# A change to a kernel

A Trainium2 kernel in Tile. Each change is traced through the code before it is run; then its result is given, and at the end why.

## The inputs

From the reference program:

~~~python
D_MODEL = 1024
BATCH = 1
SEQ = 512
DEPTH = 1
CHUNK = 64
CONV_WIDTH = D_MODEL // 2
CONV_GROUPS = 8
CONV_K = 3
ATTN_HEADS = 8
HEAD_DIM = 64
ATTN_WIDTH = ATTN_HEADS * HEAD_DIM
N_BRANCH = 2
Q_BLOCK = 128
FFN_HIDDEN = 2816
FFN_CONV_K = 3
EPS = 1e-6
IN_SPLITS = (CONV_WIDTH, CONV_WIDTH, CONV_WIDTH, ATTN_WIDTH, ATTN_WIDTH, ATTN_WIDTH, ATTN_HEADS, N_BRANCH * D_MODEL)
IN_WIDTH = sum(IN_SPLITS)
kernel_name = "hybrid_gated_conv_fox_convffn"
_drawn_inputs = setup_inputs
def setup_inputs(seed: int = 0) -> dict:
    key = jax.random.key(seed)
    ks = jax.random.split(key, 16)
    f32 = jnp.float32
    L = DEPTH
    x = jax.random.normal(ks[0], (BATCH, SEQ, D_MODEL), f32)
    norm_mix_g = 1.0 + 0.02 * jax.random.normal(ks[1], (L, D_MODEL), f32)
    w_in = jax.random.normal(ks[2], (L, D_MODEL, IN_WIDTH), f32) * D_MODEL ** -0.5
    b_f = 2.0 + 0.5 * jax.random.normal(ks[3], (L, ATTN_HEADS), f32)
    b_gate = 0.02 * jax.random.normal(ks[4], (L, N_BRANCH * D_MODEL), f32)
    conv_mix_w = jax.random.normal(ks[5], (L, CONV_K, CONV_WIDTH), f32) * CONV_K ** -0.5
    w_out_conv = jax.random.normal(ks[6], (L, CONV_WIDTH, D_MODEL), f32) * CONV_WIDTH ** -0.5
    w_out_attn = jax.random.normal(ks[7], (L, ATTN_WIDTH, D_MODEL), f32) * ATTN_WIDTH ** -0.5
    w_o = jax.random.normal(ks[8], (L, D_MODEL, D_MODEL), f32) * D_MODEL ** -0.5
    norm_ffn_g = 1.0 + 0.02 * jax.random.normal(ks[9], (L, D_MODEL), f32)
    w_up = jax.random.normal(ks[10], (L, D_MODEL, 2 * FFN_HIDDEN), f32) * D_MODEL ** -0.5
    conv_ffn_w = jax.random.normal(ks[11], (L, FFN_CONV_K, 2 * FFN_HIDDEN), f32) * FFN_CONV_K ** -0.5
    w_down = jax.random.normal(ks[12], (L, FFN_HIDDEN, D_MODEL), f32) * FFN_HIDDEN ** -0.5
    norm_f_g = 1.0 + 0.02 * jax.random.normal(ks[13], (D_MODEL,), f32)
    return {"x": x, "norm_mix_g": norm_mix_g, "w_in": w_in, "b_f": b_f, "b_gate": b_gate,
            "conv_mix_w": conv_mix_w, "w_out_conv": w_out_conv, "w_out_attn": w_out_attn,
            "w_o": w_o, "norm_ffn_g": norm_ffn_g, "w_up": w_up, "conv_ffn_w": conv_ffn_w,
            "w_down": w_down, "norm_f_g": norm_f_g}
def setup_inputs(seed=0):
    import zlib
    import numpy as np
    out = dict(_drawn_inputs(seed))
    spreads = {}
    factors = {'norm_mix_g': 2.673, 'b_gate': 8.0, 'norm_ffn_g': 11.562, 'norm_f_g': 7.506}
    for name, (base, spread) in spreads.items():
        noise = np.random.default_rng([zlib.crc32(name.encode()), seed]).standard_normal(out[name].shape)
        drawn = base * np.exp(spread * noise) if base else spread * noise
        out[name] = __import__('jax').numpy.asarray(drawn.astype(out[name].dtype))
    for name, factor in factors.items():
        out[name] = (out[name] * factor).astype(out[name].dtype)
    return out
~~~

## The kernel

This version passes the check below.

~~~python
from contextlib import ExitStack
import concourse.bass as bass
import concourse.tile as tile
from concourse import mybir
from concourse.masks import make_identity
from concourse._compat import with_exitstack
F32 = mybir.dt.float32
F32R = mybir.dt.float32r
AF = mybir.ActivationFunctionType
ALU = mybir.AluOpType
P = 128
D = 1024
S = 512
KB = D // P
NT = S // P
H = 8
HD = 64
CW = 512
FFN = 2816
NP = FFN // P
EPS = 1e-6
PIN = True
NWARM = 10
NPP = 4
NCT = 5
POOL_OUT = (1, 3, 5)
BIG = 1e30
G1, G2, GF, BG, CM, CF, BF = 0, 8, 16, 24, 40, 52, 184
ME, MO = 185, 186
NV = 187
VW = 4 * HD + H
WC = 2 * (S + H)
@with_exitstack
def block_kernel(ctx, tc, xT, vecs, wv, win, wmix, wo, wup, wdn, outT):
    nc = tc.nc
    PSUM = bass.MemoryType.PSUM
    cp = ctx.enter_context(tc.tile_pool(name="cp", bufs=1))
    wp = ctx.enter_context(tc.tile_pool(name="wp", bufs=2))
    ps = ctx.enter_context(tc.tile_pool(name="ps", bufs=1, space=PSUM))
    def keep(ins):
        return tc.keep_in_program_order(ins) if PIN else ins
    def bank(i, name):
        return ps.tile([P, S], F32, tag=f"b{i}", name=name)
    def ring(*ids):
        st = [0]
        def f(name):
            st[0] += 1
            return bank(ids[(st[0] - 1) % len(ids)], name)
        return f
    vec = cp.tile([P, NV], F32, tag="vec", name="vec")
    nc.gpsimd.dma_start(vec, vecs)
    def col(i):
        return vec[:, i : i + 1]
    ident = cp.tile([P, P], F32, tag="ident", name="ident")
    make_identity(nc, ident)
    ones = cp.tile([P, P], F32, tag="ones", name="ones")
    nc.vector.memset(ones, 1.0)
    strip = cp.tile([P, S], F32, tag="strip", name="strip")
    nc.gpsimd.memset(strip, 0.0)
    nc.gpsimd.affine_select(
        out=strip[:, 3 * P :],
        in_=strip[:, 3 * P :],
        compare_op=ALU.is_ge,
        fill=BIG,
        base=0,
        pattern=[[-1, P]],
        channel_multiplier=1,
    )
    tbl = cp.tile([P, 1], F32, tag="tbl", name="tbl")
    nc.scalar.activation(tbl, ones[:, :1], AF.Exp)
    warm = bank(7, "warm")
    for i in range(NWARM):
        keep(nc.tensor.matmul(warm[:, :P], ones, ones, start=True, stop=True))
    def chunk(src, name, ncol=D, dve=False):
        raw = wp.tile([P, WC], F32, tag="raw", name=f"raw_{name}", bufs=3)[:, :ncol]
        nc.sync.dma_start(raw, src)
        hi = wp.tile([P, WC], F32R, tag="whi", name=f"whi_{name}", bufs=2)[:, :ncol]
        lo = wp.tile([P, WC], F32R, tag="wlo", name=f"wlo_{name}", bufs=2)[:, :ncol]
        if dve:
            nc.vector.tensor_copy(hi, raw)
        else:
            nc.scalar.activation(hi, raw, AF.Copy)
        nc.vector.tensor_sub(lo, raw, hi.bitcast(F32))
        return hi, lo
    def mm3(out, wh, wl, xh, xl, start, stop):
        keep(nc.tensor.matmul(out, wh, xh, start=start, stop=False))
        keep(nc.tensor.matmul(out, wl, xh, start=False, stop=False))
        keep(nc.tensor.matmul(out, wh, xl, start=False, stop=stop))
    ex = cp.tile([P, NT], F32, tag="ex", name="ex")
    nc.gpsimd.memset(ex, -0.5)
    def rstd_col(sums, n, bc, name):
        pc = bank(bc, f"pc_{name}")
        for i, sq in enumerate(sums):
            for t in range(n):
                keep(nc.tensor.matmul(
                    pc[:, t : t + 1], sq[:, t * P : (t + 1) * P], ones[:, 0:1],
                    start=i == 0 and t == 0, stop=i == len(sums) - 1 and t == n - 1,
                ))
        ms = cp.tile([P, NT], F32, tag="ms", name=f"ms_{name}", bufs=2)
        nc.vector.tensor_scalar(ms[:, :n], pc[:, :n], 1.0 / D, EPS, op0=ALU.mult, op1=ALU.add)
        rc = cp.tile([P, NT], F32, tag="rc", name=f"rc_{name}", bufs=2)
        nc.gpsimd.tensor_tensor(rc[:, :n], ms[:, :n], ex[:, :n], op=ALU.pow)
        dg = cp.tile([P, NT, P], F32, tag="dg", name=f"dg_{name}")
        for t in range(n):
            nc.vector.tensor_scalar_mul(dg[:, t, :], ident, rc[:, t : t + 1])
        return rc, dg
    def rstd_bc(dg, n, bb, name):
        pb = bank(bb, f"pb_{name}")
        keep(nc.tensor.matmul(
            pb[:, : n * P], ones, dg.rearrange("p a b -> p (a b)")[:, : n * P], start=True, stop=True
        ))
        return pb
    def rstd_sb(pb, name):
        rb = cp.tile([P, S], F32, tag="rb", name=f"rb_{name}")
        nc.scalar.activation(rb, pb, AF.Copy)
        return rb
    ab = ExitStack()
    abp = ab.enter_context(tc.tile_pool(name="abp", bufs=1))
    xgh = abp.tile([P, KB, S], F32R, tag="xgh", name="xgh")
    xgl = abp.tile([P, KB, S], F32R, tag="xgl", name="xgl")
    oth = abp.tile([P, 4, S], F32R, tag="oth", name="oth")
    otl = abp.tile([P, 4, S], F32R, tag="otl", name="otl")
    ych = abp.tile([P, 4, S], F32R, tag="ych", name="ych")
    ycl = abp.tile([P, 4, S], F32R, tag="ycl", name="ycl")
    at = ExitStack()
    ap = at.enter_context(tc.tile_pool(name="ap", bufs=1, side="right"))
    def ct(name):
        return ap.tile([P, S], F32, tag="ct", name=name, bufs=NCT)
    vh = ap.tile([P, NT, 4, 3, HD], F32R, tag="vh", name="vh")
    vl = ap.tile([P, NT, 4, 3, HD], F32R, tag="vl", name="vl")
    for t in (vh, vl):
        nc.gpsimd.memset(t.bitcast(F32)[:, :, :, 1, :], 0.0)
    ssq = cp.tile([P, S], F32, tag="ssq", name="ssq1")
    pa = [bank(t, f"pa{t}") for t in range(NT)]
    pb_ = [bank(4 + t, f"pb{t}") for t in range(NT // 2)]
    pb = [pb_[t // 2][:, (t % 2) * 4 * HD : (t % 2 + 1) * 4 * HD] for t in range(NT)]
    xs2 = None
    for kb in range(KB):
        if kb % 2 == 0:
            xs2 = ap.tile([P, 2, S], F32, tag="qt" if kb < 4 else "ka", name=f"xs{kb}", bufs=2)
        xs = xs2[:, kb % 2, :]
        nc.sync.dma_start(xs, xT[:, kb, :])
        wh, wl = chunk(wv[kb], f"v{kb}", S + H, kb == 0)
        nc.scalar.activation(xgh[:, kb, :], xs, AF.Copy, scale=col(G1 + kb))
        nc.vector.scalar_tensor_tensor(
            xgl[:, kb, :], xs, col(G1 + kb), xgh.bitcast(F32)[:, kb, :], op0=ALU.mult, op1=ALU.subtract
        )
        if kb == 0:
            nc.scalar.activation(ssq, xs, AF.Square)
        else:
            sq = ap.tile([P, S], F32, tag="pp", name=f"sq{kb}", bufs=NPP)
            nc.scalar.activation(sq, xs, AF.Square)
            nc.gpsimd.tensor_add(ssq, ssq, sq)
        for t in range(NT):
            ts = slice(t * P, (t + 1) * P)
            xh, xl = xgh[:, kb, ts], xgl[:, kb, ts]
            mm3(pa[t][:, :VW], xh, xl, wh[:, :VW], wl[:, :VW], kb == 0, kb == KB - 1)
            mm3(pb[t], xh, xl, wh[:, VW:], wl[:, VW:], kb == 0 and t % 2 == 0, kb == KB - 1 and t % 2 == 1)
            if (kb, t) == (KB - 1, 0):
                rc1, dg1 = rstd_col([ssq], NT, 6, "n1")
    def proj(idx, name, evac, bank):
        st = {}
        def half(i):
            if i == 0:
                st["w"] = chunk(win[idx], name)
                st["p"] = bank(f"p_{name}")
            wh, wl = st["w"]
            for kb in range(4 * i, 4 * i + 4):
                ks = slice(kb * P, (kb + 1) * P)
                mm3(st["p"], wh[:, ks], wl[:, ks], xgh[:, kb, :], xgl[:, kb, :], kb == 0, kb == KB - 1)
            if i == 1:
                evac(st["p"])
        return [lambda: half(0), lambda: half(1)]
    QB = [ap.tile([P, 2, S], F32R, tag=f"qb{i}", name=f"qb{i}") for i in range(2)]
    KBt = [ap.tile([P, 2, S], F32R, tag=f"kb{i}", name=f"kb{i}") for i in range(2)]
    for t in (*QB, *KBt):
        nc.gpsimd.memset(t.bitcast(F32)[HD : HD + 4, :, :], 1.0)
    QT, KA = {}, {}
    def mv(dst, src):
        nc.sync.dma_start(dst.bitcast(F32), src.bitcast(F32))
    def put_f(dst, f0):
        mv(dst, fr[f0 : f0 + H + 1 : H, :])
    def evac_qk(pr, isq, late=None):
        def f(p):
            nm = f"{'q' if isq else 'k'}{pr}"
            t = ct(f"t_{nm}")
            if isq:
                nc.vector.scalar_tensor_tensor(t, p, -(HD ** -0.5), rb1, op0=ALU.mult, op1=ALU.mult)
            else:
                nc.vector.tensor_mul(t, p, rb1)
            hi = ap.tile([P, S], F32R, tag="qkh", name=f"h_{nm}", bufs=1)
            lo = ap.tile([P, S], F32R, tag="qkl", name=f"l_{nm}", bufs=1)
            nc.scalar.activation(hi, t, AF.Copy)
            nc.vector.tensor_sub(lo, t, hi.bitcast(F32))
            a = ap.tile([P, 2, S], F32R, tag="qt" if isq else "ka", name=f"a_{nm}", bufs=2)
            b = (QB if isq else KBt)[pr % 2]
            (QT if isq else KA)[pr] = a
            for e in range(2):
                hs = slice(e * HD, (e + 1) * HD)
                mv(a[:HD, e, :], hi[hs, :])
                mv(a[HD:, e, :], (lo if isq else hi)[hs, :])
                mv(b[:HD, e, :], (hi if isq else lo)[hs, :])
                h = 2 * pr + e
                f0 = h + (2 * H if isq else 0)
                r = HD + (0 if isq else 2)
                aux = (b[r : r + 2, e, :], f0)
                if late is None:
                    put_f(*aux)
                else:
                    late.append(aux)
        return f
    def taps(u, z, w):
        nc.scalar.activation(u, z, AF.Copy, scale=col(w + 2))
        nc.vector.scalar_tensor_tensor(
            u[:, 1:], z[:, : S - 1], col(w + 1), u[:, 1:], op0=ALU.mult, op1=ALU.add
        )
        nc.vector.scalar_tensor_tensor(
            u[:, 2:], z[:, : S - 2], col(w), u[:, 2:], op0=ALU.mult, op1=ALU.add
        )
    cst = {}
    def evac_cc(i):
        def f(p):
            cst[i] = ct(f"cc{i}")
            nc.vector.tensor_mul(cst[i], p, rb1)
        return f
    def evac_cin(i):
        def f(p):
            z, u = ct(f"z{i}"), ct(f"u{i}")
            nc.vector.tensor_mul(z, p, rb1)
            nc.gpsimd.tensor_mul(z, z, cst[i])
            taps(u, z, CM + 3 * i)
            cst[i] = u
        return f
    def evac_cb(i):
        def f(p):
            y = ct(f"y{i}")
            nc.vector.tensor_mul(y, p, rb1)
            nc.gpsimd.tensor_mul(y, y, cst[i])
            nc.scalar.activation(ych[:, i, :], y, AF.Copy)
            nc.vector.tensor_sub(ycl[:, i, :], y, ych.bitcast(F32)[:, i, :])
        return f
    PT, PA = {}, {}
    def scores(pr, e, qb):
        n = (qb + 1) * P
        nn = max(n, 256)
        qs = slice(qb * P, (qb + 1) * P)
        s = bank_s(f"s{pr}{e}{qb}")
        keep(nc.tensor.matmul(s[:, :nn], QT[pr][:, e, qs], KA[pr][:, e, :nn], start=True, stop=False))
        keep(nc.tensor.matmul(
            s[:, :nn], QB[pr % 2][: HD + 4, e, qs], KBt[pr % 2][: HD + 4, e, :nn], start=False, stop=True
        ))
        m = ap.tile([P, 4], F32, tag="m", name=f"m{pr}{e}{qb}", bufs=6)
        nc.vector.tensor_tensor_reduce(
            s[:, :n], s[:, :n], strip[:, S - n :], 1.0, 3.0e38, ALU.add, ALU.min, m[:, 0:1]
        )
        pt = ap.tile([P, S], F32, tag="pp", name=f"pp{pr}{e}{qb}", bufs=NPP)
        nc.scalar.activation(
            pt[:, :n], s[:, :n], AF.Exp, scale=-1.0, bias=m[:, 0:1], accum_out=m[:, 1:2]
        )
        nc.vector.reciprocal(m[:, 2:3], m[:, 1:2])
        nc.gpsimd.tensor_scalar(pt[:, :n], pt[:, :n], m[:, 2:3], 0.0, op0=ALU.mult, op1=ALU.add)
        PA[pr, e, qb] = pt
    def transp(pr, e, qb):
        n = (qb + 1) * P
        half, r = qb // 2, qb % 2
        if r == 0:
            PT[pr, e, half] = [
                ap.tile([P, 2 * half + 2, 2 * P], F32R, tag=f"pt{x}{half}", name=f"pt{x}{pr}{e}{half}", bufs=2) for x in "hl"
            ]
        th, tl = PT[pr, e, half]
        pt = PA.pop((pr, e, qb))
        tp = bank_t(f"tp{pr}{e}{qb}")
        for kb in range(qb + 1):
            ks = slice(kb * P, (kb + 1) * P)
            keep(nc.tensor.transpose(tp[:, ks], pt[:, ks], ident))
        rs = slice(r * P, (r + 1) * P)
        src = tp[:, :n].rearrange("p (a b) -> p a b", b=P)
        nc.scalar.activation(th[:, : qb + 1, rs], src, AF.Copy)
        nc.vector.tensor_sub(tl[:, : qb + 1, rs], src, th.bitcast(F32)[:, : qb + 1, rs])
    def attend(pr, half):
        o = bank(7, f"o{pr}{half}")
        nk = 2 * half + 2
        for e in range(2):
            th, tl = PT.pop((pr, e, half))
            for kb in range(nk):
                cs = slice(P, 2 * P) if kb == nk - 1 else slice(0, 2 * P)
                wh = vh[:, kb, pr, e : e + 2, :].rearrange("p a b -> p (a b)")
                wl = vl[:, kb, pr, e : e + 2, :].rearrange("p a b -> p (a b)")
                mm3(
                    o[:, cs], wh, wl, th[:, kb, cs], tl[:, kb, cs],
                    e == 0 and kb == 0, e == 1 and kb == nk - 1,
                )
        hs = slice(half * 2 * P, (half + 1) * 2 * P)
        nc.scalar.activation(oth[:, pr, hs], o[:, : 2 * P], AF.Copy)
        nc.vector.tensor_sub(otl[:, pr, hs], o[:, : 2 * P], oth.bitcast(F32)[:, pr, hs])
    def run_all(fs):
        for f in fs:
            f()
    fr = ap.tile([4 * H, S], F32R, tag="fr", name="fr")
    zn = ap.tile([P, NT, 4, H], F32, tag="zn", name="zn")
    for t in range(NT):
        src = pa[t][:, 4 * HD : VW].unsqueeze(1).to_broadcast([P, 4, H])
        nc.vector.tensor_scalar_mul(zn[:, t], src, rc1[:, t : t + 1])
    def forget():
        n = 4 * H
        bf, me, mo = vec[:n, BF : BF + 1], vec[:n, ME : ME + 1], vec[:n, MO : MO + 1]
        z, e, o = ct("fz")[:n, :], ct("fe")[:n, :], ct("fo")[:n, :]
        nc.scalar.activation(e, pz[:n, :], AF.Abs, bias=bf)
        nc.scalar.activation(e, e, AF.Exp, scale=-1.0)
        nc.scalar.activation(e, e, AF.Ln, bias=1.0)
        nc.vector.tensor_scalar(z, pz[:n, :], bf, 0.0, op0=ALU.add, op1=ALU.min)
        nc.vector.tensor_sub(z, z, e)
        nc.gpsimd.memset(o, 1.0)
        nc.vector.tensor_tensor_scan(e, o, z, 0.0, op0=ALU.mult, op1=ALU.add)
        hi = ap.tile([n, S], F32R, tag="ct", name="fh", bufs=NCT)
        nc.scalar.activation(hi, e, AF.Copy)
        nc.vector.tensor_sub(e, e, hi.bitcast(F32))
        nc.vector.tensor_scalar_mul(e, e, mo)
        nc.vector.scalar_tensor_tensor(fr, hi.bitcast(F32), me, e, op0=ALU.mult, op1=ALU.add)
    for t in range(NT):
        for g, (p, w) in enumerate(((pa[t], 4 * HD), (pb[t], 4 * HD))):
            src = p[:, :w].rearrange("p (a b c) -> p a b c", a=2, b=2)
            for e in range(2):
                pr = slice(2 * g, 2 * g + 2)
                nc.scalar.activation(vh[:, t, pr, 2 * e, :], src[:, :, e, :], AF.Copy, scale=rc1[:, t : t + 1])
                nc.vector.scalar_tensor_tensor(
                    vl[:, t, pr, 2 * e, :], src[:, :, e, :], rc1[:, t : t + 1],
                    vh.bitcast(F32)[:, t, pr, 2 * e, :], op0=ALU.mult, op1=ALU.subtract,
                )
    aux0 = []
    f0, f1 = proj(12, "q0", evac_qk(0, True, aux0), ring(7))
    f0()
    rb1 = rstd_sb(rstd_bc(dg1, NT, 6, "n1"), "n1")
    f1()
    run_all(proj(16, "k0", evac_qk(0, False, aux0), ring(6)))
    pz = bank(7, "pz")
    for t in range(NT):
        keep(nc.tensor.transpose(
            pz[: 4 * H, t * P : (t + 1) * P], zn[:, t].rearrange("p a b -> p (a b)"), ident
        ))
    forget()
    for a in aux0:
        put_f(*a)
    run_all(proj(13, "q1", evac_qk(1, True), ring(0)))
    run_all(proj(17, "k1", evac_qk(1, False), ring(1)))
    acc, bank_s, bank_t = ring(0, 1, 2), ring(3, 4), ring(5, 6)
    def conv(i):
        return (
            proj(4 + i, f"cc{i}", evac_cc(i), acc)
            + proj(8 + i, f"cin{i}", evac_cin(i), acc)
            + proj(i, f"cb{i}", evac_cb(i), acc)
        )
    def qk(pr):
        return proj(12 + pr, f"q{pr}", evac_qk(pr, True), acc) + proj(16 + pr, f"k{pr}", evac_qk(pr, False), acc)
    fill = conv(0) + qk(2) + conv(1) + qk(3) + conv(2) + conv(3)
    units = [(pr, e, qb) for pr in range(4) for hf in range(2) for qb in (2 * hf, 2 * hf + 1) for e in range(2)]
    LT, LA = 3, 5
    for i in range(max(len(units) + LA, len(fill))):
        if i < len(units):
            scores(*units[i])
        if i < len(fill):
            fill[i]()
        if 0 <= i - LT < len(units):
            transp(*units[i - LT])
        if 0 <= i - LA < len(units):
            pr, e, qb = units[i - LA]
            if e == 1 and qb % 2 == 1:
                attend(pr, qb // 2)
    at.close()
    acc = ring(*range(8))
    xp = ctx.enter_context(tc.tile_pool(name="xp", bufs=1, side="right"))
    x1 = xp.tile([P, KB, S], F32, tag="x1", name="x1")
    x1h = xp.tile([P, KB, S], F32R, tag="x1h", name="x1h")
    x1l = xp.tile([P, KB, S], F32R, tag="x1l", name="x1l")
    mg = ExitStack()
    mp = mg.enter_context(tc.tile_pool(name="mp", bufs=1))
    mh = mp.tile([P, KB, S], F32R, tag="mh", name="mh")
    ml = mp.tile([P, KB, S], F32R, tag="ml", name="ml")
    def mt(name):
        return mp.tile([P, S], F32, tag="mt", name=name, bufs=6)
    def evac_gate(idx, dst):
        def f(p):
            g = mt(f"g{idx}")
            nc.vector.tensor_mul(g, p, rb1)
            nc.scalar.activation(g, g, AF.Sigmoid, bias=col(BG + idx))
            dst.append(g)
        return f
    for j in range(KB):
        gs = []
        run_all(proj(20 + j, f"ga{j}", evac_gate(j, gs), acc))
        run_all(proj(28 + j, f"gb{j}", evac_gate(8 + j, gs), acc))
        wh, wl = chunk(wmix[j], f"mix{j}")
        yc, ya = acc(f"yc{j}"), acc(f"ya{j}")
        for pp, hh, ll, o in ((yc, ych, ycl, 0), (ya, oth, otl, 4)):
            for k in range(4):
                ks = slice((o + k) * P, (o + k + 1) * P)
                mm3(pp, wh[:, ks], wl[:, ks], hh[:, k, :], ll[:, k, :], k == 0, k == 3)
        a, b = gs
        nc.vector.tensor_mul(a, a, yc)
        nc.vector.tensor_mul(b, b, ya)
        nc.gpsimd.tensor_add(a, a, b)
        nc.scalar.activation(mh[:, j, :], a, AF.Copy)
        nc.vector.tensor_sub(ml[:, j, :], a, mh.bitcast(F32)[:, j, :])
    ssq2 = cp.tile([P, S], F32, tag="ssq", name="ssq2", bufs=1)
    def square_into(ssq, x, first, pool, name):
        if first:
            nc.scalar.activation(ssq, x, AF.Square)
        else:
            sq = pool.tile([P, S], F32, tag="sq", name=name, bufs=2)
            nc.scalar.activation(sq, x, AF.Square)
            nc.gpsimd.tensor_add(ssq, ssq, sq)
    def lead(srcs, names, xh, xl, mid=None, late=None):
        w = [chunk(s, n) for s, n in zip(srcs, names)]
        p = [acc(f"p_{n}") for n in names]
        def part(i, kbs):
            for kb in kbs:
                ks = slice(kb * P, (kb + 1) * P)
                mm3(p[i], w[i][0][:, ks], w[i][1][:, ks], xh[:, kb, :], xl[:, kb, :], kb == 0, kb == KB - 1)
        part(0, range(KB - 1))
        if mid is not None:
            mid()
        part(1, range(4))
        part(0, (KB - 1,))
        part(1, range(4, KB))
        if late is not None:
            late()
        return p
    def block(src, name, xh, xl):
        wh, wl = chunk(src, name)
        q = acc(f"p_{name}")
        for kb in range(KB):
            ks = slice(kb * P, (kb + 1) * P)
            mm3(q, wh[:, ks], wl[:, ks], xh[:, kb, :], xl[:, kb, :], kb == 0, kb == KB - 1)
        return q
    po = None
    for j in range(KB):
        if j == 0:
            po = lead([wo[0], wo[1]], ["wo0", "wo1"], mh, ml)
        p = po[j] if j < 2 else block(wo[j], f"wo{j}", mh, ml)
        xr = mt(f"xr{j}")
        nc.sync.dma_start(xr, xT[:, j, :])
        nc.vector.tensor_add(x1[:, j, :], p, xr)
        nc.scalar.activation(x1h[:, j, :], x1[:, j, :], AF.Copy, scale=col(G2 + j))
        nc.vector.scalar_tensor_tensor(
            x1l[:, j, :], x1[:, j, :], col(G2 + j), x1h.bitcast(F32)[:, j, :],
            op0=ALU.mult, op1=ALU.subtract,
        )
        square_into(ssq2, x1[:, j, :], j == 0, mp, f"sq2_{j}")
    mg.close()
    ab.close()
    fp = ctx.enter_context(tc.tile_pool(name="fp", bufs=1))
    gh = fp.tile([P, NP, S], F32R, tag="gh", name="gh")
    gl = fp.tile([P, NP, S], F32R, tag="gl", name="gl")
    rb2 = None
    for j in range(NP):
        uu = []
        if j == 0:
            nrm = {}
            def mid():
                nrm["c"] = rstd_col([ssq2], NT, 6, "n2")
            def late():
                nrm["b"] = rstd_sb(rstd_bc(nrm["c"][1], NT, 7, "n2"), "n2")
            pu = lead([wup[0], wup[1]], ["up00", "up01"], x1h, x1l, mid, late)
            rb2 = nrm["b"]
        for s_ in range(2):
            p = pu[s_] if j == 0 else block(wup[2 * j + s_], f"up{j}{s_}", x1h, x1l)
            z = fp.tile([P, S], F32, tag="fz", name=f"fz{j}{s_}", bufs=3)
            nc.vector.tensor_mul(z, p, rb2)
            u = fp.tile([P, S], F32, tag="fu", name=f"fu{j}{s_}", bufs=4)
            taps(u, z, CF + 3 * (2 * j + s_))
            uu.append(u)
        a, b = uu
        nc.scalar.activation(a, a, AF.Silu)
        nc.gpsimd.tensor_mul(a, a, b)
        nc.scalar.activation(gh[:, j, :], a, AF.Copy)
        nc.vector.tensor_sub(gl[:, j, :], a, gh.bitcast(F32)[:, j, :])
    ssq3 = cp.tile([P, S], F32, tag="ssq", name="ssq3")
    def down(j, c):
        k0 = 8 * c
        nk = min(8, NP - k0)
        wh, wl = chunk(wdn[j, :, k0 * P : (k0 + nk) * P], f"dn{j}{c}", nk * P)
        def f(p, ts):
            for k in range(nk):
                ks = slice(k * P, (k + 1) * P)
                kb = k0 + k
                mm3(p, wh[:, ks], wl[:, ks], gh[:, kb, ts], gl[:, kb, ts], kb == 0, kb == NP - 1)
        return f
    full = slice(0, S)
    for j in range(KB - 1):
        p = bank(j % 4, f"pd{j}")
        for c in range(3):
            down(j, c)(p, full)
        nc.vector.tensor_add(x1[:, j, :], p, x1[:, j, :])
        square_into(ssq3, x1[:, j, :], j == 0, fp, f"sq3_{j}")
        nc.scalar.activation(x1[:, j, :], x1[:, j, :], AF.Copy, scale=col(GF + j))
    j = KB - 1
    halves = [slice(0, S // 2), slice(S // 2, S)]
    ph = [bank(3, "pdA")[:, : S // 2], bank(4, "pdB")[:, : S // 2]]
    def finish(i):
        hs = halves[i]
        x7 = x1[:, j, hs]
        nc.vector.tensor_add(x7, ph[i], x7)
        sq = fp.tile([P, S], F32, tag="sq", name=f"sq3_7{i}", bufs=2)[:, : S // 2]
        nc.scalar.activation(sq, x7, AF.Square)
        _, dg = rstd_col([ssq3[:, hs], sq], 2, 5 + i, f"n3{i}")
        pb = rstd_bc(dg, 2, 0 + i, f"n3{i}")[:, : S // 2]
        nc.scalar.activation(x7, x7, AF.Copy, scale=col(GF + j))
        rb = fp.tile([P, S // 2], F32, tag="rb3", name=f"rb3{i}")
        nc.scalar.activation(rb, pb, AF.Copy)
        for g in range(4):
            for m in (2 * g, 2 * g + 1):
                if m in POOL_OUT:
                    nc.gpsimd.tensor_mul(x1[:, m, hs], x1[:, m, hs], rb)
                else:
                    nc.vector.tensor_mul(x1[:, m, hs], x1[:, m, hs], pb)
            eng = nc.sync if g % 2 == 0 else nc.scalar
            eng.dma_start(outT[:, 2 * g : 2 * g + 2, hs], x1[:, 2 * g : 2 * g + 2, hs])
    d0 = down(j, 0)
    for i in range(2):
        d0(ph[i], halves[i])
    d12 = [down(j, c) for c in (1, 2)]
    for i in range(2):
        for d in d12:
            d(ph[i], halves[i])
        finish(i)
_INS = ["xT", "vecs", "wv", "win", "wmix", "wo", "wup", "wdn"]
_OUTS = [((P, KB, S), "float32")]
def _layout(i):
    import numpy as np
    i = {k: np.asarray(v) for k, v in i.items()}
    f = np.float32
    def cols(v):
        return v.reshape(-1, P).T
    def taps(w):
        return w.reshape(3, -1, P).transpose(2, 1, 0)
    def blocks(w):
        k, n = w.shape
        return w.reshape(k // P, P, n // P, P).transpose(2, 1, 0, 3).reshape(n // P, P, k)
    x = i["x"][0]
    wi = i["w_in"][0]
    vecs = np.zeros((P, NV), f)
    vecs[:, G1 : G1 + 8] = cols(i["norm_mix_g"][0])
    vecs[:, G2 : G2 + 8] = cols(i["norm_ffn_g"][0])
    vecs[:, GF : GF + 8] = cols(i["norm_f_g"])
    vecs[:, BG : BG + 16] = cols(i["b_gate"][0])
    vecs[:, CM : CM + 12] = taps(i["conv_mix_w"][0]).reshape(P, 12)
    cf = taps(i["conv_ffn_w"][0])
    cf = np.stack([cf[:, :NP], cf[:, NP:]], axis=2)
    vecs[:, CF : CF + 132] = cf.reshape(P, 132)
    for g, (me, mo) in enumerate(((1, 0), (0, 1), (-1, 0), (0, -1))):
        vecs[g * H : (g + 1) * H, BF] = i["b_f"][0]
        vecs[g * H : (g + 1) * H, ME] = me
        vecs[g * H : (g + 1) * H, MO] = mo
    wqk = wi[:, 3 * CW : 3 * CW + 2 * S]
    wvv = wi[:, 3 * CW + 2 * S : 3 * CW + 3 * S]
    o = 3 * CW + 3 * S
    wf = wi[:, o : o + H]
    win = np.concatenate([blocks(wi[:, : 3 * CW]), blocks(wqk), blocks(wi[:, o + H :])])
    wv = np.concatenate([wvv[:, : 4 * HD], wf, wvv[:, 4 * HD :]], axis=1).reshape(KB, P, S + H)
    wmix = np.concatenate([i["w_out_conv"][0], i["w_out_attn"][0]], axis=0)
    wup = blocks(i["w_up"][0])
    wup = np.stack([wup[:NP], wup[NP:]], axis=1).reshape(2 * NP, P, D)
    return {
        "xT": x.T.reshape(KB, P, S).transpose(1, 0, 2),
        "vecs": vecs,
        "wv": wv,
        "win": win,
        "wmix": blocks(wmix),
        "wo": blocks(i["w_o"][0]),
        "wup": wup,
        "wdn": blocks(i["w_down"][0]),
    }
def kernel(**inputs):
    import numpy as _np
    import concourse.bacc as _bacc
    import concourse.tile as _tile
    from concourse import mybir as _mybir
    from concourse.bass_utils import run_bass_kernel_spmd as _run
    laid = _layout(inputs)
    nc = _bacc.Bacc("TRN2", target_bir_lowering=False, num_devices=1)
    arrays, args = {}, []
    for name in _INS:
        a = _np.ascontiguousarray(laid[name])
        arrays[f"in_{name}_dram"] = a
        args.append(nc.dram_tensor(f"in_{name}_dram", a.shape, _mybir.dt.from_np(a.dtype), kind="ExternalInput").ap())
    for i, (shape, dtype) in enumerate(_OUTS):
        dt = _mybir.dt.from_np(_np.dtype(dtype))
        args.append(nc.dram_tensor(f"out_{i}_dram", shape, dt, kind="ExternalOutput").ap())
    with _tile.TileContext(nc) as tc:
        block_kernel(tc, *args)
    r = _run(nc, [arrays], core_ids=[0])
    got = r.results[0]["out_0_dram"]
    return _np.ascontiguousarray(got.transpose(1, 0, 2).reshape(D, S).T).reshape(1, S, D)
~~~

## The check

Each version is built for the chip and then run in the instruction-level simulator with its race detector on. The run must end, and the outputs must be finite and agree with the reference within bounds. A version can fail by a data race, a semaphore race, a deadlock, NaN or inf, wrong values, a read of memory that it has not written, or a refusal by the build. The simulator fills memory that was never written with NaN and refuses most reads of bytes that still belong to an earlier tile. Tile gives a tile its slot at its first write; tiles of one tag take their slots in the order in which the code first writes them, while other ready work may be reordered; a deadlock over slots is found when the kernel is built.

## Change 1, to the kernel above

~~~diff
--- before.py
+++ after.py
@@ -23,7 +23,6 @@
 NWARM = 10
 NPP = 4
 NCT = 5
-POOL_OUT = (1, 3, 5)
 BIG = 1e30
 G1, G2, GF, BG, CM, CF, BF = 0, 8, 16, 24, 40, 52, 184
 ME, MO = 185, 186
@@ -71,12 +70,12 @@
     warm = bank(7, "warm")
     for i in range(NWARM):
         keep(nc.tensor.matmul(warm[:, :P], ones, ones, start=True, stop=True))
-    def chunk(src, name, ncol=D, dve=False):
+    def chunk(src, name, ncol=D, first=False):
         raw = wp.tile([P, WC], F32, tag="raw", name=f"raw_{name}", bufs=3)[:, :ncol]
-        nc.sync.dma_start(raw, src)
+        (nc.scalar if first else nc.sync).dma_start(raw, src)
         hi = wp.tile([P, WC], F32R, tag="whi", name=f"whi_{name}", bufs=2)[:, :ncol]
         lo = wp.tile([P, WC], F32R, tag="wlo", name=f"wlo_{name}", bufs=2)[:, :ncol]
-        if dve:
+        if first:
             nc.vector.tensor_copy(hi, raw)
         else:
             nc.scalar.activation(hi, raw, AF.Copy)
@@ -151,13 +150,23 @@
             sq = ap.tile([P, S], F32, tag="pp", name=f"sq{kb}", bufs=NPP)
             nc.scalar.activation(sq, xs, AF.Square)
             nc.gpsimd.tensor_add(ssq, ssq, sq)
-        for t in range(NT):
-            ts = slice(t * P, (t + 1) * P)
-            xh, xl = xgh[:, kb, ts], xgl[:, kb, ts]
-            mm3(pa[t][:, :VW], xh, xl, wh[:, :VW], wl[:, :VW], kb == 0, kb == KB - 1)
-            mm3(pb[t], xh, xl, wh[:, VW:], wl[:, VW:], kb == 0 and t % 2 == 0, kb == KB - 1 and t % 2 == 1)
-            if (kb, t) == (KB - 1, 0):
-                rc1, dg1 = rstd_col([ssq], NT, 6, "n1")
+        def vmm(t, x, w, start, stop):
+            xt = x[:, kb, t * P : (t + 1) * P]
+            keep(nc.tensor.matmul(pa[t][:, :VW], xt, w[:, :VW], start=start, stop=stop))
+            keep(nc.tensor.matmul(
+                pb[t], xt, w[:, VW:], start=start and t % 2 == 0, stop=stop and t % 2 == 1
+            ))
+        trio = ((xgh, wh), (xgh, wl), (xgl, wh))
+        if kb == 0:
+            for i, (x, w) in enumerate(trio):
+                for t in range(NT):
+                    vmm(t, x, w, i == 0, False)
+        else:
+            for t in range(NT):
+                for i, (x, w) in enumerate(trio):
+                    vmm(t, x, w, False, kb == KB - 1 and i == 2)
+                if (kb, t) == (KB - 1, 0):
+                    rc1, dg1 = rstd_col([ssq], NT, 6, "n1")
     def proj(idx, name, evac, bank):
         st = {}
         def half(i):
@@ -317,28 +326,36 @@
         nc.vector.tensor_sub(e, e, hi.bitcast(F32))
         nc.vector.tensor_scalar_mul(e, e, mo)
         nc.vector.scalar_tensor_tensor(fr, hi.bitcast(F32), me, e, op0=ALU.mult, op1=ALU.add)
+    def evac_v(g, t):
+        p = (pa, pb)[g][t]
+        src = p[:, : 4 * HD].rearrange("p (a b c) -> p a b c", a=2, b=2)
+        pr = slice(2 * g, 2 * g + 2)
+        for e in range(2):
+            nc.scalar.activation(vh[:, t, pr, 2 * e, :], src[:, :, e, :], AF.Copy, scale=rc1[:, t : t + 1])
+            nc.vector.scalar_tensor_tensor(
+                vl[:, t, pr, 2 * e, :], src[:, :, e, :], rc1[:, t : t + 1],
+                vh.bitcast(F32)[:, t, pr, 2 * e, :], op0=ALU.mult, op1=ALU.subtract,
+            )
+    for t in (0, 1):
+        evac_v(1, t)
     for t in range(NT):
-        for g, (p, w) in enumerate(((pa[t], 4 * HD), (pb[t], 4 * HD))):
-            src = p[:, :w].rearrange("p (a b c) -> p a b c", a=2, b=2)
-            for e in range(2):
-                pr = slice(2 * g, 2 * g + 2)
-                nc.scalar.activation(vh[:, t, pr, 2 * e, :], src[:, :, e, :], AF.Copy, scale=rc1[:, t : t + 1])
-                nc.vector.scalar_tensor_tensor(
-                    vl[:, t, pr, 2 * e, :], src[:, :, e, :], rc1[:, t : t + 1],
-                    vh.bitcast(F32)[:, t, pr, 2 * e, :], op0=ALU.mult, op1=ALU.subtract,
-                )
+        evac_v(0, t)
+    for t in (2, 3):
+        evac_v(1, t)
     aux0 = []
     f0, f1 = proj(12, "q0", evac_qk(0, True, aux0), ring(7))
     f0()
     rb1 = rstd_sb(rstd_bc(dg1, NT, 6, "n1"), "n1")
     f1()
-    run_all(proj(16, "k0", evac_qk(0, False, aux0), ring(6)))
-    pz = bank(7, "pz")
+    f0, f1 = proj(16, "k0", evac_qk(0, False, aux0), ring(6))
+    pz = bank(4, "pz")
     for t in range(NT):
         keep(nc.tensor.transpose(
             pz[: 4 * H, t * P : (t + 1) * P], zn[:, t].rearrange("p a b -> p (a b)"), ident
         ))
+    f0()
     forget()
+    f1()
     for a in aux0:
         put_f(*a)
     run_all(proj(13, "q1", evac_qk(1, True), ring(0)))
@@ -355,19 +372,23 @@
     fill = conv(0) + qk(2) + conv(1) + qk(3) + conv(2) + conv(3)
     units = [(pr, e, qb) for pr in range(4) for hf in range(2) for qb in (2 * hf, 2 * hf + 1) for e in range(2)]
     LT, LA = 3, 5
-    for i in range(max(len(units) + LA, len(fill))):
-        if i < len(units):
+    gp = []
+    fill += proj(20, "ga0", gp.append, acc) + proj(28, "gb0", gp.append, acc)
+    n = len(units)
+    for i in range(n + LA):
+        if i < n:
             scores(*units[i])
-        if i < len(fill):
-            fill[i]()
-        if 0 <= i - LT < len(units):
+        take = 1 if i < n + LA - 1 else len(fill)
+        for _ in range(min(take, len(fill))):
+            fill.pop(0)()
+        if 0 <= i - LT < n:
             transp(*units[i - LT])
-        if 0 <= i - LA < len(units):
+        if 0 <= i - LA < n:
             pr, e, qb = units[i - LA]
             if e == 1 and qb % 2 == 1:
                 attend(pr, qb // 2)
     at.close()
-    acc = ring(*range(8))
+    acc = ring(3, 4, 5, 6, 0, 1, 2, 7)
     xp = ctx.enter_context(tc.tile_pool(name="xp", bufs=1, side="right"))
     x1 = xp.tile([P, KB, S], F32, tag="x1", name="x1")
     x1h = xp.tile([P, KB, S], F32R, tag="x1h", name="x1h")
@@ -387,8 +408,12 @@
         return f
     for j in range(KB):
         gs = []
-        run_all(proj(20 + j, f"ga{j}", evac_gate(j, gs), acc))
-        run_all(proj(28 + j, f"gb{j}", evac_gate(8 + j, gs), acc))
+        if j == 0:
+            evac_gate(0, gs)(gp[0])
+            evac_gate(8, gs)(gp[1])
+        else:
+            run_all(proj(20 + j, f"ga{j}", evac_gate(j, gs), acc))
+            run_all(proj(28 + j, f"gb{j}", evac_gate(8 + j, gs), acc))
         wh, wl = chunk(wmix[j], f"mix{j}")
         yc, ya = acc(f"yc{j}"), acc(f"ya{j}")
         for pp, hh, ll, o in ((yc, ych, ycl, 0), (ya, oth, otl, 4)):
@@ -451,6 +476,7 @@
     fp = ctx.enter_context(tc.tile_pool(name="fp", bufs=1))
     gh = fp.tile([P, NP, S], F32R, tag="gh", name="gh")
     gl = fp.tile([P, NP, S], F32R, tag="gl", name="gl")
+    acc = ring(*range(6))
     rb2 = None
     for j in range(NP):
         uu = []
@@ -479,8 +505,8 @@
         k0 = 8 * c
         nk = min(8, NP - k0)
         wh, wl = chunk(wdn[j, :, k0 * P : (k0 + nk) * P], f"dn{j}{c}", nk * P)
-        def f(p, ts):
-            for k in range(nk):
+        def f(p, ts, a=0, b=nk):
+            for k in range(a, b):
                 ks = slice(k * P, (k + 1) * P)
                 kb = k0 + k
                 mm3(p, wh[:, ks], wl[:, ks], gh[:, kb, ts], gl[:, kb, ts], kb == 0, kb == NP - 1)
@@ -496,33 +522,36 @@
     j = KB - 1
     halves = [slice(0, S // 2), slice(S // 2, S)]
     ph = [bank(3, "pdA")[:, : S // 2], bank(4, "pdB")[:, : S // 2]]
-    def finish(i):
+    def fin_sum(i):
         hs = halves[i]
         x7 = x1[:, j, hs]
         nc.vector.tensor_add(x7, ph[i], x7)
         sq = fp.tile([P, S], F32, tag="sq", name=f"sq3_7{i}", bufs=2)[:, : S // 2]
         nc.scalar.activation(sq, x7, AF.Square)
-        _, dg = rstd_col([ssq3[:, hs], sq], 2, 5 + i, f"n3{i}")
+        nc.scalar.activation(x7, x7, AF.Copy, scale=col(GF + j))
+        return sq
+    def fin_col(i, sq):
+        return rstd_col([ssq3[:, halves[i]], sq], 2, 5 + i, f"n3{i}")[1]
+    def fin_out(i, dg):
+        hs = halves[i]
         pb = rstd_bc(dg, 2, 0 + i, f"n3{i}")[:, : S // 2]
-        nc.scalar.activation(x7, x7, AF.Copy, scale=col(GF + j))
-        rb = fp.tile([P, S // 2], F32, tag="rb3", name=f"rb3{i}")
-        nc.scalar.activation(rb, pb, AF.Copy)
-        for g in range(4):
-            for m in (2 * g, 2 * g + 1):
-                if m in POOL_OUT:
-                    nc.gpsimd.tensor_mul(x1[:, m, hs], x1[:, m, hs], rb)
-                else:
-                    nc.vector.tensor_mul(x1[:, m, hs], x1[:, m, hs], pb)
-            eng = nc.sync if g % 2 == 0 else nc.scalar
-            eng.dma_start(outT[:, 2 * g : 2 * g + 2, hs], x1[:, 2 * g : 2 * g + 2, hs])
+        for g, (a, b) in enumerate(((0, 1), (1, 3), (3, 5), (5, 7), (7, 8))):
+            for m in range(a, b):
+                nc.vector.tensor_mul(x1[:, m, hs], x1[:, m, hs], pb)
+            (nc.sync, nc.scalar)[g % 2].dma_start(outT[:, a:b, hs], x1[:, a:b, hs])
     d0 = down(j, 0)
     for i in range(2):
         d0(ph[i], halves[i])
-    d12 = [down(j, c) for c in (1, 2)]
-    for i in range(2):
-        for d in d12:
-            d(ph[i], halves[i])
-        finish(i)
+    d1, d2 = down(j, 1), down(j, 2)
+    d1(ph[0], halves[0])
+    d2(ph[0], halves[0])
+    sqA = fin_sum(0)
+    d1(ph[1], halves[1])
+    dgA = fin_col(0, sqA)
+    d2(ph[1], halves[1])
+    sqB = fin_sum(1)
+    fin_out(0, dgA)
+    fin_out(1, fin_col(1, sqB))
 _INS = ["xT", "vecs", "wv", "win", "wmix", "wo", "wup", "wdn"]
 _OUTS = [((P, KB, S), "float32")]
 def _layout(i):
~~~

### Trace

1. The diff, in order.
 - `POOL_OUT` goes.
 - `chunk` renames `dve` to `first`; the v0 load moves to the scalar queue.
 - The V matmuls (banks 0–5) become `vmm`, with another order at kb=0.
 - V evacuation becomes `evac_v`, reordered.
 - `pz` moves from bank 7 to bank 4; k0 is split around `forget()` (tag `ct`).
 - The fill list gains ga0 and gb0 and is popped; `acc` becomes ring(3,4,5,6,0,1,2,7).
 - j=0 gates read `gp[0]` and `gp[1]`.
 - FFN `acc` becomes banks 0–5.
 - `finish` splits into `fin_sum`, `fin_col` and `fin_out`; output multiplies are all on VectorE, with five stores; tag `rb3` goes.

2. `chunk(wv[kb], f"v{kb}", S + H, kb == 0)` passes the flag fourth, where `first` now stands. No caller uses `dve=`. `nc.scalar` may issue plain DMAs; the Trainium skill's DMA page lists ACT beside SP as an HWDGE issuer. Tile orders the copy behind the load. Closed.

3. Do the V sums still start properly when two groups share a bank? At kb=0, i=0:
 - t=0 writes pa[0] with start, and pb[0] (bank 4, cols 0–255) with start.
 - t=1 writes pb[1] (bank 4, cols 256–511) with `start and t % 2 == 0` False.
 - t=2 starts bank 5, and t=3 follows without start.

 The Trainium skill's PSUM page says first_mm clears the bank's bits on the written quadrants and a flagless matmul overwrites where a bit is clear. So pb[1] overwrites in its disjoint columns. Passes i=1 and i=2 then accumulate with no further start. For kb=1..7 start is always False. Stop falls at kb=7, i=2: for pa on every t, for pb on t=1 and t=3. Widths are VW=264 and 520−264=256. Each product xh·wh, xh·wl, xl·wh occurs once per kb and t. The sums are the same terms.

4. Does `rstd_col` still run, and before its readers? It sits at (7, 0), bank 6, which V never used. The pc matmuls need `ssq` through kb=7, traced earlier in that trip. `rc1` and `dg1` are bound before the zn loop.

5. `evac_v` runs (1,0),(1,1), then g=0 for t=0..3, then (1,2),(1,3): eight calls, each (g,t) once. `p[:, : 4 * HD]` is 256 columns, and pb views are 256 wide. The head slice `2*g : 2*g+2` is as before.

6. Is bank 4 free for `pz`? Its tile `pb_[0]` is read only by `evac_v(1, 0)` and `evac_v(1, 1)`, both traced before `pz`'s first transpose. zn reads only pa. TensorE order is q0 first half, `rstd_bc` (bank 6), q0 second half, four transposes into bank 4, then k0 into bank 6. The transposes wait on evacuations that need rc1, whose matmuls lie earlier on TensorE, so no cycle forms. k0's bank 6 waits for `rb1`, whose ACT copy needs only the earlier `rstd_bc`. The transposes cover columns 0–511 of 32 rows, all that `forget` reads. `bank_s` next takes bank 4 for the second score, after `forget`'s reads, with start=True.

7. Can the `ct` ring of five lock? Allocation is now t_q0, fe, fz, fo, fh, then t_k0. The first five fill the slots. t_k0 needs one back: t_q0 is released after its `lo` subtraction, which waits on nothing later. The tiles of `forget` depend on pz and vec alone, not on k0. `run_all` for q1 comes after the `put_f` calls. Those read `fr`, written by `forget`, and aux0 has four entries, two from q0 and two from k0, all appended before the loop. Their destinations are rows 64–67 of QB[0] and KBt[0], memset beforehand. No cycle.

8. Fill count: 4×6 + 2×4 = 32 halves, plus 4 gives 36. Loop i=0..36, n=32. Trips 0..35 pop one each, emptying the list at i=35. Trip 36 has take 0. Halves 0..31 land in the same trips as before: q2 ends at i=9 and k3 at i=19, ahead of units 16 and 24. q2's QB[0] refill at i=7 is traced after `scores(units[7])`, the last of pair 0. `n` at function level is not read by closures, since `scores`, `transp` and `forget` bind their own.

9. Which banks do ga0 and gb0 take, and does anything overwrite them before j=0? Sixteen projections precede them in ring(0,1,2), so ga0 is number 16, bank 1, and gb0 is number 17, bank 2. Their prior occupants, cc3 and cin3, are evacuated by then. Scores use 3 and 4, transposes 5 and 6, attend 7. The new ring gives yc0=3, ya0=4, ga1=5, gb1=6, yc1=0, ya1=1. Bank 1 is reused only at j=1, after `evac_gate(0, gs)(gp[0])` in code order; bank 2 is reused by ga2. `gp.append` receives the PSUM tile, and `proj` had taken the old `acc` by argument. `xgh` and `rb1` outlive `at.close()`. Gate indices 0 and 8 match. The pending tiles live in PSUM, so closing `ap` does not touch them.

10. FFN ring. `lead` and `block` look up `acc` late, so they see banks 0–5. The mix ring made 2+28=30 draws; wo takes draws 30..37: banks 2,7,3,4,5,6,0,1. up00 takes bank 0 after wo6's add, up01 takes bank 1 after wo7's add; both adds follow matmuls already issued. `mid` uses bank 6 (wo5) and `late` bank 7 (wo1), both evacuated by adds that wait on nothing in FFN. No circular wait appears.

11. Tail. `f(p, ts, a=0, b=nk)` keeps all k. Bank 3: d0, d1, d2 for half 0. Bank 4: d0, d1, then bank 5 sums, then d2. Those sums start only bank 5, so bank 4's written bits stay. Chunk tag `whi` with two slots: d2 takes d0's slot, whose reads all come before.

12. Is the single `dg` slot a trap? `dg` in cp has bufs=1. dgA is written in `fin_col(0)` and read by `rstd_bc` in `fin_out(0, dgA)`. `fin_col(1, sqB)` is an argument evaluated only after `fin_out(0, ...)` returns, so dgB follows dgA's last read. The reverse order would have locked. Tag `sq` with two slots: sqA is read by bank 5 sums; sqB takes sq3_6's slot after the GpSimd add.

13. `fin_sum` squares x7 before scaling it by GF, so the norm is right. `fin_out` multiplies one SBUF and one PSUM operand on VectorE, which is legal. Ranges 0–1, 1–3, 3–5, 5–7, 7–8 cover all eight rows of `x1` once. `pb` in banks 0 and 1 replaces pd4 and pd5, already added. `rb3` and `POOL_OUT` have no reader left.

14. Weighing: no fault was found. The riskiest accesses are the one-slot `dg` across the halves, closed by the argument order of `fin_out(1, fin_col(1, sqB))`, and the gate sums held in banks 1 and 2, closed by ring(3,4,5,6,0,1,2,7) and the j=0 evacuation. The forecast is a pass.

Verdict before the run: it passes the check (chance of passing: 91 in 100).

### Result

The version passed the check.

## Why change 1 passed

A near version deadlocked:

~~~text
DeadlockException: Deadlock detected!
Tile pb_n2_3196 (needed by I-3197, InstMatmult from kernel.py::108) is waiting for a slot of tag 'b7' of pool 'ps' (bufs=1); all of that tag's slots are held by p_up01_3133.
Tile whi_up20_3296 (needed by I-3298, InstActivation from kernel.py::81) is waiting for a slot of tag 'whi' of pool 'wp' (bufs=2); all of that tag's slots are held by whi_up10_3218, whi_up11_3255.
Tile raw_up31_3409 (needed by I-3410, InstDMACopy from kernel.py::75) is waiting for a slot of tag 'raw' of pool 'wp' (bufs=3); all of that tag's slots are held by raw_up20_3294, raw_up21_3331, raw_up30_3372.
[cut]
~~~

From that version to this one:

~~~diff
--- before.py
+++ after.py
@@ -477,4 +477,5 @@
     gh = fp.tile([P, NP, S], F32R, tag="gh", name="gh")
     gl = fp.tile([P, NP, S], F32R, tag="gl", name="gl")
+    acc = ring(*range(6))
     rb2 = None
     for j in range(NP):
~~~

The place that could most easily have broken is the first FFN trip. `lead` draws banks for up00 and up01, and `late` then calls `rstd_bc` on bank 7. The two projections stay in their banks until `nc.vector.tensor_mul(z, p, rb2)`, and `rb2` comes from that very `rstd_bc`. So neither may hold bank 7.

`acc = ring(*range(6))` ensures this: up00 takes bank 0 and up01 bank 1, and the FFN ring never touches 6 or 7.

Without the line, ring(3,4,5,6,0,1,2,7) runs on. The mix loop draws 2 + 7×4 = 30 and wo draws 8, so up00 is draw index 38, bank 2, and up01 is index 39, bank 7. The message names this pair: `pb_n2_3196` waits for a slot of tag `b7`, held by `p_up01_3133`. The other waits it lists are likely backlog behind that cycle.

The kernel before the change was protected by count: its range(8) ring drew 32 + 8 = 40, so up00 and up01 fell on banks 0 and 1. Moving ga0 and gb0 out of that ring removed this protection: with 38 draws, even the range(8) order would put up00 and up01 on banks 6 and 7.

The deciding rule is one slot per bank tag, freed only after the tile's last access; the one slot comes from the code (`bufs=1`) and its holder from the message.

On a chip. No chip run of this version is shown, and a pass in the simulator leaves that open.

The trace in hindsight. The forecast was right. Step 10 decided it: `lead` sees banks 0–5, while `mid` and `late` use 6 and 7. It did not recount what would follow without the new ring.

Step 8 is false in "q2 ends at i=9": q2's halves are fill entries 6 and 7, so q2 ends at i=7, and k2 ends at i=9. Step 7 is inexact in "rows 64–67 of QB[0] and KBt[0]": `r = HD + (0 if isq else 2)` sends the copies to rows 64–65 of QB[0] and rows 66–67 of KBt[0], and the other two rows of each keep the memset's 1.0.

Step 12's "The reverse order would have locked" is not supported: the first half's `rstd_bc` matmul needs only dgA and bank 0, neither of which waits on dgB, so the printed lines show no cycle (not run). The pass settles for the checker the gates held in banks 1 and 2, the `ct` slots and `pz` in bank 4. No step rested on left-out lines.

To carry over. When a change alters a bank ring's order or its number of draws, recount which banks later tiles get, and check that no tile awaiting a statistic occupies the fixed bank in which that statistic is computed.
